# A change to a kernel

A Trainium2 kernel in Tile. Each change is traced through the code before it is run; then its result is given, and at the end why.

## The inputs

From the reference program:

~~~python
D_MODEL = 1024
BATCH = 1
SEQ = 1024
DEPTH = 1
RET_HEADS = 4
RET_DK = 256
RET_DV = 512
RET_CHUNK = 128
RET_QK_W = RET_HEADS * RET_DK
RET_V_W = RET_HEADS * RET_DV
ATT_GROUPS = ((128, 1), (512, 4), (2048, 16))
N_ATT_GROUPS = len(ATT_GROUPS)
ATT_HEADS_PER_GROUP = 4
ATT_HEAD_DIM = 128
ATT_GROUP_W = ATT_HEADS_PER_GROUP * ATT_HEAD_DIM
N_ATT_HEADS = N_ATT_GROUPS * ATT_HEADS_PER_GROUP
REL_BUCKETS = 32
REL_MAX_DIST = 2048
D_FF = 4 * D_MODEL
N_BRANCHES = 2
RMS_EPS = 1e-6
GN_EPS = 1e-5
ROPE_BASE = 10000.0
IN_SIZES = ([RET_QK_W, RET_QK_W, RET_V_W, RET_V_W]
            + [ATT_GROUP_W] * (3 * N_ATT_GROUPS)
            + [D_MODEL] * N_BRANCHES)
IN_COLS = sum(IN_SIZES)
IN_OFFSETS = [sum(IN_SIZES[:i + 1]) for i in range(len(IN_SIZES) - 1)]
kernel_name = "hybrid_retention_dilated_attn_block"
_drawn_inputs = setup_inputs
def setup_inputs(seed: int = 0) -> dict:
    key = jax.random.key(seed)
    ks = jax.random.split(key, 18)
    nrm = jax.random.normal
    f32 = jnp.float32
    return {
        "x": nrm(ks[0], (BATCH, SEQ, D_MODEL), f32),
        "c": nrm(ks[1], (BATCH, D_MODEL), f32),
        "w_ada": nrm(ks[2], (DEPTH, D_MODEL, 6 * D_MODEL), f32) * D_MODEL ** -0.5,
        "b_ada": nrm(ks[3], (DEPTH, 6 * D_MODEL), f32) * 0.02,
        "norm1_g": 1.0 + 0.02 * nrm(ks[4], (DEPTH, D_MODEL), f32),
        "w_in": nrm(ks[5], (DEPTH, D_MODEL, IN_COLS), f32) * D_MODEL ** -0.5,
        "rel_bias": nrm(ks[6], (REL_BUCKETS, N_ATT_HEADS), f32) * 0.5,
        "ret_gn_g": 1.0 + 0.02 * nrm(ks[7], (DEPTH, RET_V_W), f32),
        "ret_gn_b": 0.02 * nrm(ks[8], (DEPTH, RET_V_W), f32),
        "w_ret_out": nrm(ks[9], (DEPTH, RET_V_W, D_MODEL), f32) * RET_V_W ** -0.5,
        "w_att_out": nrm(ks[10], (DEPTH, ATT_GROUP_W, D_MODEL), f32) * ATT_GROUP_W ** -0.5,
        "w_o": nrm(ks[11], (DEPTH, D_MODEL, D_MODEL), f32) * D_MODEL ** -0.5,
        "norm2_g": 1.0 + 0.02 * nrm(ks[12], (DEPTH, D_MODEL), f32),
        "w_ff1": nrm(ks[13], (DEPTH, D_MODEL, D_FF), f32) * D_MODEL ** -0.5,
        "w_ff2": nrm(ks[14], (DEPTH, D_FF, D_MODEL), f32) * D_FF ** -0.5,
        "norm_f_g": 1.0 + 0.02 * nrm(ks[15], (D_MODEL,), f32),
    }
def setup_inputs(seed=0):
    import zlib
    import numpy as np
    out = dict(_drawn_inputs(seed))
    spreads = {}
    factors = {'norm1_g': 5.291,
     'ret_gn_g': 21.418,
     'ret_gn_b': 21.525,
     'norm2_g': 13.749,
     'norm_f_g': 21.063,
     'rel_bias': 14.762}
    for name, (base, spread) in spreads.items():
        noise = np.random.default_rng([zlib.crc32(name.encode()), seed]).standard_normal(out[name].shape)
        drawn = base * np.exp(spread * noise) if base else spread * noise
        out[name] = __import__('jax').numpy.asarray(drawn.astype(out[name].dtype))
    for name, factor in factors.items():
        out[name] = (out[name] * factor).astype(out[name].dtype)
    return out
~~~

## The kernel

This version passes the check below. Parts that the changes do not touch are left out, as marked.

~~~python
import itertools
import math
from contextlib import ExitStack
import numpy as np
import concourse.bass as bass
import concourse.tile as tile
from concourse import mybir
from concourse._compat import with_exitstack
F32 = mybir.dt.float32
F32R = mybir.dt.float32r
AF = mybir.ActivationFunctionType
ALU = mybir.AluOpType
AX = mybir.AxisListType
P = 128
# ... lines 15 to 44 left out
class Steps:
# ... lines 46 to 49 left out
    def mark(self):
        self.marks.append(sum(len(loads) for loads, _, _ in self.steps))
    def add(self, body, loads=(), manual=False):
        self.steps.append((list(loads), body, manual))
    def run(self, pre):
# ... lines 55 to 70 left out
        def prepare(s, room, only=False):
# ... lines 72 to 74 left out
            while len(results[s]) < len(loads):
# ... lines 76 to 80 left out
                elif only:
# ... lines 82 to 84 left out
                results[s].append(prep(raws.pop(state["used"])))
# ... lines 86 to 102 left out
                        room -= weights_of(t)
                        if len(results[t]) < len(self.steps[t][0]):
                            break
                body(*args)
@with_exitstack
def block_kernel(ctx, tc, io, stop=None, dbg=None):
    nc = tc.nc
    ctx.enter_context(tc.manual_schedule())
    def fv(t):
        return t.bitcast(F32)
    dram = ctx.enter_context(tc.tile_pool(name="dram", bufs=1, space=bass.MemoryType.DRAM))
    cst = ctx.enter_context(tc.tile_pool(name="cst", bufs=1))
    wraw = ctx.enter_context(tc.tile_pool(name="wraw", bufs=3))
    whl = ctx.enter_context(tc.tile_pool(name="whl", bufs=3))
    PS = {}
    def banks(single):
        if PS:
            PS["ctx"].close()
        PS["i"] = PS.get("i", 0) + 1
        PS["ctx"] = ExitStack()
        PS["p"] = PS["ctx"].enter_context(tc.tile_pool(name=f"psum{PS['i']}", bufs=2, space=bass.MemoryType.PSUM,
                                                       reuse_waits="tile"))
        PS["n"] = 8 if single else 4
    banks(True)
    def ps_mm(name):
        return PS["p"].tile([P, 2, 512], F32, tag="mm", bufs=2, name=name)
    def ps_s(name, shape=(P, 512)):
        return PS["p"].tile(list(shape), F32, tag="s", bufs=PS["n"], name=name)
    vec = cst.tile([P, VC_W], F32, name="vec")
    ct = cst.tile([P, CS_W], F32, name="ct")
    mods = cst.tile([P, 48], F32, name="mods")
    a1 = cst.tile([P, NK], F32, name="a1")
    a2 = cst.tile([P, NK], F32, name="a2")
    dsh = cst.tile([P, NK // 2], F32, name="dsh")
    pad = cst.tile([P, 2 * NK], F32, name="ng2")
    ng2 = pad[:, :NK]
    gnt = cst.tile([P, 64], F32, name="gnt")
    gnv = gnt[:, :32], gnt[:, 32:]
    ident = ct[:, CS_ID:CS_ID + P]
    ones = ct[:, CS_ONE:CS_ONE + 1]
    mhalf = ct[:, CS_MH:CS_MH + 8]
    SH1, SC1, G1, SH2, SC2, G2 = (8 * i for i in range(6))
    steps = Steps(nc, wraw, 3)
    def split_w(raw):
        hi = whl.tile([P, 1024], F32R, tag="wh", name=raw.name + "h")
        lo = whl.tile([P, 1024], F32R, tag="wl", name=raw.name + "l")
        nc.scalar.copy(hi, raw)
        nc.vector.tensor_sub(lo, raw, fv(hi))
        return hi, lo
    split_w.weight = True
    def mm3(outs, w, xs, first, last, skip=False):
        wh, wl = w
        for o, (xh, xl) in zip(outs, xs):
            nc.tensor.matmul(o, wl, xh, start=first, stop=False, skip_group_check=skip)
        for o, (xh, xl) in zip(outs, xs):
            nc.tensor.matmul(o, wh, xl, start=False, stop=False, skip_group_check=skip)
        for o, (xh, xl) in zip(outs, xs):
            nc.tensor.matmul(o, wh, xh, start=False, stop=last, skip_group_check=skip)
    def wk(w, k):
        return w[0][:, k * P:(k + 1) * P], w[1][:, k * P:(k + 1) * P]
    ORDER = ("11", "s1", "s3", "s2", "12", "22", "s4")
    OPERAND = {"11": "11", "12": "21", "s1": "t1", "s2": "t2", "s3": "t3", "22": "t4", "s4": "22"}
    BANK = {"11": 0, "12": 0, "s1": 1, "s4": 1, "s2": 2, "s3": 3, "22": 3}
    class Blocks:
        def __init__(self, name, operands, slots, kept, place, sums, temps, out):
# ... lines 168 to 174 stand in the diff
                b21, b22 = self.raw[q, 2][:, :512], self.raw[q, 2][:, 512:]
                if self.low and self.low[:2] == (q, {"s2": "s1", "s4": "s2"}.get(n)):
                    self.flush()
                if n[0] == "s":
                    if n == "s1":
                        self.s[q] = self.sums(f"{self.name}s{q}")
                    src = self.s[q][:, int(n == "s3")]
                    x, y = {"s1": (b21, b22), "s2": (src, b11), "s3": (b21, b11), "s4": (src, b12)}[n]
                    nc.vector.tensor_add(src, x, y)
                else:
                    src = {"11": b11, "12": b12, "22": b22}[n]
                kind = self.slots.pop(0)
                t = self.place(kind, f"{self.name}w{q}{n}")
                nc.scalar.copy(t[:, :512], src)
                self.flush()
                self.low = q, n, t, src
                self.w[q, n] = t, kind
        def flush(self):
            if self.low:
                _, _, t, src = self.low
                self.low = None
                nc.vector.tensor_sub(t[:, 512:], src, fv(t[:, :512]))
        def mm(self, q, n, ms=range(4)):
            if self.low and self.low[:2] == (q, n):
                self.flush()
            bank = BANK[n]
            ps = self.ps.setdefault(q, [None] * 4)
            if ps[bank] is None:
                ps[bank] = ps_s(f"{self.name}p{q}{bank}")
            t, kind = self.w[q, n]
            for m in ms:
                mm3([ps[bank]], (t[:, m * P:m * P + P], t[:, 512 + m * P:512 + m * P + P]), [self.x[OPERAND[n], m]],
                    m == 0 and n not in ("12", "s4", "22"), m == 3, True)
            if ms[-1] == 3 and self.kept(kind):
                self.slots.append(kind)
        def post(self, q, n):
            a, d, b, c = self.ps[q]
            if n == "11":
                self.t[q] = self.temps(f"{self.name}t{q}")
# ... lines 214 to 220 stand in the diff
            elif n == "12":
                self.out(q, "11", a)
            elif n == "22":
                self.out(q, "21", c, u)
            elif n == "s4":
                self.out(q, "12", u, d)
        def run(self, items, sums, before=lambda q, n: None, after=lambda q, n: None, ahead=()):
            items_ahead = lambda i: i + 1 < len(items) and items[i + 1][1] in ahead
            for i, (q, n) in enumerate(items):
                before(q, n)
                self.mm(q, n)
                if n in ahead:
                    self.post(q, n)
                while sums and len(self.slots) > 1:
# ... lines 235 to 241 stand in the diff
    right0 = r0.enter_context(tc.tile_pool(name="right0", bufs=1, side="right"))
    cb = right0.tile([P, 1024], F32, name="cb")
    hpool_ctx = ExitStack()
    hpool = hpool_ctx.enter_context(tc.tile_pool(name="hpool", bufs=1))
    hh = [hpool.tile([P, S], F32R, name=f"hh{k}") for k in range(NK)]
    hl = [hpool.tile([P, S], F32R, name=f"hl{k}") for k in range(NK)]
    def halves(h, l):
        return [(h[:, :512], l[:, :512]), (h[:, 512:], l[:, 512:])]
    hx = [halves(hh[k], hl[k]) for k in range(NK)]
    decay = right0.tile([P, H * C], F32, name="decay")
    cs = right0.tile([P, 2, S], F32, name="cossin")
    x_ctx = ExitStack()
    xpool = x_ctx.enter_context(tc.tile_pool(name="xpool", bufs=1, reuse_waits="tile"))
    def x4(name, dt=F32):
        return xpool.tile([P, 1024], dt, tag="x", bufs=26, name=name)
    xt = [x4(f"xt{k}") for k in range(NK)]
    rb1 = x4("rb1")
    onehot = [x4("onehot0"), x4("onehot1")]
    rows = [x4("rows"), onehot[1][:, 384:]]
    brow_d = [dram.tile([12, 384], F32, name=f"browd{g}") for g in range(3)]
    bias_d = [[dram.tile([P, 384], F32, name=f"biasd{g}_{a}") for a in range(4)] for g in range(3)]
    early = {}
    def early_load(k):
        for i in (SC1 + k, SH1 + k):
            early[i] = x4(f"em{i}")
            nc.sync.dma_start(early[i], io["w_ada"][i])
        nc.sync.dma_start(xt[k], io["xT"][k])
    def rstd_rows(acc, name, pool, meanwhile=None):
        nb = acc.shape[1] // P
        ss = ps_s(name + "ss")
        for b in range(nb):
            nc.tensor.matmul(ss[:, b:b + 1], acc[:, b * P:(b + 1) * P], ones, start=True, stop=True)
        if meanwhile:
            meanwhile()
        return rstd_of(ss[:, :nb], name, pool)
    def rstd_of(ss, name, pool):
        nb = ss.shape[1]
        rs = pool.tile([P, 8], F32, tag="rs", bufs=2, name=name + "rs")
        nc.vector.tensor_scalar(rs[:, :nb], ss, 1.0 / D, RMS_EPS, op0=ALU.mult, op1=ALU.add)
        nc.gpsimd.tensor_tensor(rs[:, :nb], rs[:, :nb], mhalf[:, :nb], op=ALU.pow)
        return rs
    def rstd_bcast(rs, b0, nb, name):
        rb = ps_s(name + "rb")
        for b in range(nb):
            nc.tensor.matmul(rb[:, b * P:(b + 1) * P], rs[:, b0 + b:b0 + b + 1].to_broadcast([P, P]),
                             ident, start=True, stop=True)
        return rb[:, :nb * P]
    bs1 = xpool.tile([P, NK], F32, name="bs1")
    rel = xpool.tile([P, 12], F32, name="rel")
    dsh1 = xpool.tile([P, NK // 2], F32, name="dsh1")
    ss1 = xpool.tile([P, NK], F32, name="ss1")
    first = {"lows": []}
    def bias_cut(t, g):
        return t[0][:, 384 * g:384 * g + 384] if g < 2 else t[1][:, :384]
    def startup(issue, prepare, limits):
        limits = iter(limits)
        first["release"] = lambda: issue(next(limits))
        crow, orow = x4("crow")[:1], x4("orow")[:1, :P]
        nc.vector.memset(rel[32:33], 1.0)
        nc.vector.memset(orow, 1.0)
        nc.sync.dma_start(crow, io["c"])
        xn = [x4(f"xn{b}") for b in range(NC)]
        for b in range(NC):
            nc.sync.dma_start(xn[b], io["x"][b])
            if b == 1:
# ... lines 307 to 334 left out
        first["lows"].pop(0)()
        mod1(1, (SH1,))
    def bias_rows(g):
# ... lines 338 to 340 left out
        nc.scalar.copy(r, ps)
# ... lines 342 to 411 left out
        shape, dt, bufs = R_SMALL[n]
# ... lines 413 to 416 left out
    yt_d = {n: dram.tile([P, 8, 512], F32, name=f"y{n}") for n in ("t1", "t2", "t3", "t4")}
    YB = ("11", "12", "21", "22")
    WN = ("11", "12", "22", "s1", "s2", "s3", "s4")
    wv_d = {n: [dram.tile([P, 1024], F32, name=f"wrv{n}{j}") for j in range(4)] for n in WN}
    ws_d = {n: [dram.tile([P, 1024], F32, name=f"wro{n}{j}") for j in range(4)] for n in WN}
    WB = {"s1": 2, "s3": 2, "11": 0, "12": 1, "22": 3}
    copies = [(d, src, n, j) for d, src in ((wv_d, "w_rv"), (ws_d, "w_ret_out"))
              for ns in (("s1", "s3"), ("11",), ("12",), ("22",)) for j in range(4) for n in ns]
    def copy_block():
        if copies:
            d, src, n, j = copies.pop(0)
            nc.sync.dma_start(d[n][j], io[src][WB[n], j])
            if n == "s3":
                quarter_sums(d, io[src], j)
    def quarter_sums(d, src, j):
        s1, s2, s3, s4 = (d[f"s{i}"][j] for i in (1, 2, 3, 4))
        def add(out, x):
            nc.gpsimd.dma_start(out, x, accum_op=ALU.add, max_dma_last_dim=8192)
        add(s1, src[3, j])
        add(s3, src[0, j])
        nc.gpsimd.dma_start(s2, s1)
        add(s2, src[0, j])
        nc.gpsimd.dma_start(s4, s2)
        add(s4, src[1, j])
# ... lines 441 to 448 left out
    def result_sums():
# ... lines 450 to 452 left out
        dma_sum(yt_d["t2"], yt_d["t1"], b22)
        dma_sum(yt_d["t4"], yt_d["t2"], b21)
# ... lines 455 to 458 left out
    def fetch(i):
# ... lines 460 to 462 left out
        elif i == 0:
# ... lines 464 to 477 left out
    def jit_qk(i):
# ... lines 479 to 484 left out
        nc.scalar.copy(t[:, 0], src)
        nc.gpsimd.tensor_sub(t[:, 1], src, fv(t[:, 0]))
        hd["j", i] = t
    def s_kt(i):
# ... lines 489 to 503 left out
        nc.scalar.copy(sm, ps[:, :C])
        nc.vector.tensor_add(sm, sm, ps[:, C:2 * C])
        nc.vector.tensor_mul(sm, sm, decay[:, h * C:(h + 1) * C])
        nc.scalar.copy(smh, sm)
# ... lines 508 to 515 left out
    def on_T(h, c):
        po = ps_s(f"oT{h}{c}", (P, 4, P))
        on = hd["o", h, c]
        if c == 0:
            hd["on", h] = [etile(f"on{h}{e}") for e in range(4)]
        for e in range(4):
            nc.tensor.transpose(po[:, e, :], on[:, e * P:(e + 1) * P], ident)
        for e in range(4):
            nc.scalar.copy(hd["on", h][e][:, c * C:(c + 1) * C], po[:, e, :])
# ... lines 525 to 535 left out
    def chunk(h, c, ahead, w=None):
# ... lines 537 to 551 left out
        if c < NC - 1:
            kh, kl = hd["k", g]
            for i in range(2):
                kv = ps_s(f"kv{h}{c}{i}")
                mm3([kv], (kh[:, i, :], kl[:, i, :]), [(vh, vl)], True, True)
                kvs.append(kv)
# ... lines 558 to 565 left out
        ahead(2)
# ... lines 567 to 574 left out
        if c < NC - 1:
            for i in range(2):
                nc.scalar.copy(sh[:, i, :], st[:, i, :])
# ... lines 578 to 592 left out
        on = p.tile([P, DV], F32, tag="on", bufs=1, name=f"onm{h}{c}")
# ... lines 594 to 606 left out
    def av_k(g, k, w):
# ... lines 608 to 621 left out
        for c in range(NC) if k == NK - 1 else ():
# ... lines 623 to 625 left out
            nc.scalar.copy(o, av[g][c])
            nc.sync.dma_start(va_d[g][c * C:(c + 1) * C], o)
    def split_first(raw):
        hi = whl.tile([P, 1024], F32R, tag="wh", name=raw.name + "h")
        lo = whl.tile([P, 1024], F32R, tag="wl", name=raw.name + "l")
        nc.scalar.copy(hi, raw)
        first["lows"].append(lambda: nc.vector.tensor_sub(lo, raw, fv(hi)))
        return hi, lo
    split_first.weight = True
    def av_first(kk):
        def body(ahead, w):
            for k in (2 * kk, 2 * kk + 1):
                if k == 0:
                    for j, rb in enumerate(first["rb"]):
                        nc.scalar.copy(rb1[:, 512 * j:512 * j + 512], rb)
                if k % 2 == 0:
                    ahead(1)
                if k + 1 < NK:
                    h1_mods(k + 1)
                    h1_scale(k + 1)
                    if first["lows"]:
                        first["lows"].pop(0)()
# ... lines 648 to 650 left out
                    elif k + 2 < NK:
# ... lines 652 to 681 left out
    for m in range(4):
# ... lines 683 to 685 left out
        XA["t4", m] = hh[2 * m][:, 512:], hl[2 * m][:, 512:]
    def sums_of_h(name):
        low = None
        for m in range(4):
# ... lines 690 to 696 left out
            elif name == "t3":
                r = e1
                nc.vector.scalar_tensor_tensor(r, e1, dsh1[:, m:m + 1], o1, op0=ALU.add, op1=ALU.subtract)
            elif name == "t2":
# ... lines 701 to 705 left out
            if name != "t4":
                t = x4(f"xa{name}{m}", F32R)
                XA[name, m] = t[:, :512], t[:, 512:]
            if low:
                nc.vector.tensor_sub(low[0], low[1], fv(low[2]))
            hi, lo = XA[name, m]
            nc.scalar.copy(hi, r)
            low = lo, r, hi
        nc.vector.tensor_sub(low[0], low[1], fv(low[2]))
    AB = {}
    ABW = io["w_av"]
    def avb_tile(n, part, name):
        if n in (2, 4, 6) or n > 11:
            return x4(name, F32R)
        return whl.tile([P, 1024], F32R, tag="w" + part, name=name)
# ... lines 721 to 730 left out
    def avb_sum(j, n):
# ... lines 732 to 734 left out
        avb_add(pairs_of(AB["s", j]), {"s1": "22", "s2": "11", "s4": "12"}[n], j)
    ABSEQ = ("11", "12", "s1", "s2", "s3", "22", "s4")
    def avb_fetch(i, j):
        n = ABSEQ[i]
        raw = AB["w", i, j] = cs[:, j] if n == "s3" else x4(f"abr{n}{j}")
        nc.sync.dma_start(pairs_of(raw), avb_src("21" if n == "s3" else "22", j))
        if n == "s3":
            avb_add(pairs_of(raw), "11", j)
    def avb_split(m, j=None):
        n = m if j is None else 2 * m + j
        sign = 1.0 if j is None else float(VPLAN[ABSEQ[m]][1])
        if j is not None and ABSEQ[m] in ("s1", "s2", "s4"):
# ... lines 747 to 756 left out
        if j is not None and ABSEQ[m] in ("s1", "s2"):
            avb_sum(j, {"s1": "s2", "s2": "s4"}[ABSEQ[m]])
# ... lines 759 to 774 left out
    def avb_post(i, p):
# ... lines 776 to 780 left out
        if n in ("11", "s2"):
            nc.scalar.copy(r1, ps)
# ... lines 783 to 788 left out
        elif n == "s3":
            nc.vector.tensor_sub(r2, r2, ps)
        elif n == "22":
# ... lines 792 to 794 left out
        blk = {"12": "11", "s4": "12", "s3": "22", "22": "21"}[n]
        c = p + 4 * (int(blk[1]) - 1)
        nc.sync.dma_start(va_d[int(blk[0])][c * C:(c + 1) * C], r1 if n == "s4" else r2)
    def av_blocks(ahead):
# ... lines 799 to 801 left out
        work = {(0, 0): [lambda: avb_split(2), lambda: avb_split(3)],
                (0, 1): [lambda: sums_of_h("t1")], (0, 2): [lambda: avb_split(2, 0)],
                (0, 3): [lambda: sums_of_h("t3")], (1, 0): [lambda: avb_split(2, 1)],
                (2, 0): [lambda: sums_of_h("t2")],
# ... lines 806 to 809 left out
                (3, 2): [lambda: sums_of_h("t4"), tables],
# ... lines 811 to 816 left out
                (5, 2): [lambda: a_load(1, 1), lambda: a_load(1, 2), lambda: BA.prep((0, "s3"))],
                (5, 3): [lambda: BA.prep((0, "s2"))]}
# ... lines 819 to 829 left out
    NA = len(PAIRS)
    OA = {}
    def a_load(q, part):
# ... lines 833 to 835 left out
        if q == 0 or q % 2 == 0 and part == 2:
            r = x4(f"wa{q}{part}")
        else:
            r = wraw.tile([P, 1024], F32, tag="raw", name=f"wa{q}{part}")
        nc.sync.dma_start(r, src[2 * i + part - 1])
        BA.raw[q, part] = r
# ... lines 842 to 849 left out
    def a_out(q, n, x, y=None):
# ... lines 851 to 858 left out
        elif pair[0] == "a" and pair[1] == 2:
# ... lines 860 to 868 left out
        if n in ("12", "21"):
            if pair[0] == "g":
                dst = gate_d[GATES[2 * pair[1] + i]]
            elif pair[0] == "a":
# ... lines 873 to 891 left out
    def queries_keys(ahead):
# ... lines 893 to 895 left out
        sums = [(q, n) for q in range(NA) for n in ORDER][4:]
        while len(BA.slots) > 1:
            BA.prep(sums.pop(0))
        def before(q, n):
            if n == ORDER[0] and q + 2 < NA:
                for part in (1, 2):
                    a_load(q + 2, part)
        turns = []
        def after(q, n):
            if n in ("s1", "s2", "12"):
# ... lines 906 to 910 left out
            if n == ORDER[-1] and PAIRS[q][0] == "r":
                while turns:
                    drain(turns.pop())
                turns.append(rotate(q))
            if q == NA - 1 and n in ("12", "s4"):
                v_load(n == "s4")
# ... lines 917 to 919 left out
        BA.run([(q, n) for q in range(NA) for n in ORDER], sums, before, after)
        while turns:
            drain(turns.pop())
        values(ahead)
    VPLAN = {"11": ("11", 1, "a"), "12": ("21", 1, "b"), "s1": ("t1", 1, "c"), "s2": ("t2", -1, "a"),
             "s3": ("t3", -1, "a"), "22": ("t4", -1, "a"), "s4": ("22", 1, "c")}
    VSEQ = [(hp, n) for hp in range(2) for n in VPLAN]
    V = {"post": []}
    def v_place(i, part, j):
        name = f"vw{part}{i}{j}"
        return whl.tile([P, 1024], F32R, tag="w" + part, name=name) if i % 3 == 1 and i < 13 else x4(name, F32R)
# ... lines 931 to 935 left out
    def v_w(i, j):
# ... lines 937 to 939 left out
        V["low", i, j] = lo, hi, sign
    def v_low(i, j):
        lo, hi, sign = V.pop(("low", i, j))
# ... lines 943 to 956 left out
    def v_post(i, p):
# ... lines 958 to 962 left out
        if n in ("11", "s2"):
            nc.scalar.copy(r1, ps)
# ... lines 965 to 969 left out
        if n != "s4" and i > len(VSEQ) - 4:
            t = x4(f"vo{i}{p}", F32R).rearrange("p (a b) -> p a b", a=2)
        elif n != "s4":
# ... lines 973 to 976 left out
        else:
            src, dst = {"12": (r1, r1), "s3": (r2, r2), "s4": (r1, r2)}[n]
            (nc.vector.tensor_sub if n == "s3" else nc.vector.tensor_add)(dst, src, ps)
            nc.scalar.copy(t[:, 0], dst)
            nc.vector.tensor_sub(t[:, 1], dst, fv(t[:, 0]))
        blk = {"12": "11", "s4": "12", "s3": "22", "22": "21"}[n]
        nc.sync.dma_start(v_d[2 * hp + int(blk[0]) - 1][:, p + 4 * (int(blk[1]) - 1)], fv(t))
    def values(ahead):
# ... lines 985 to 987 left out
        for i, (hp, n) in enumerate(VSEQ):
            if i + 2 <= last:
                v_load(i + 2)
            for p in range(4):
                v_mm(i, p)
                if V["post"]:
                    v_post(*V["post"].pop())
                V["post"].append((i, p))
# ... lines 996 to 1007 left out
                if i == last - 1 and p == 3:
                    ahead(2)
# ... lines 1010 to 1013 left out
        v_post(*V["post"].pop())
# ... lines 1015 to 1021 left out
    steps.add(av_blocks, manual=True)
    steps.add(queries_keys, manual=True)
    later_mods = [G1 + k for k in range(NK)] + [SH2 + k for k in range(NK)] + \
                 [SC2 + k for k in range(NK)] + [G2 + k for k in range(NK)]
    for h in range(H):
        for c in range(NC):
            steps.add((lambda h, c: lambda ahead, *w: chunk(h, c, ahead, *w))(h, c),
# ... lines 1029 to 1099 left out
    def k_split(pair, g, a, ps):
        hi, lo = ring(f"kh{pair}{g}{a}"), ring(f"kl{pair}{g}{a}")
        src, h_, l_ = by_blocks(ps, g), shaped(hi, g), shaped(lo, g)
        nc.scalar.copy(h_, src)
        nc.vector.tensor_sub(l_, src, fv(h_))
        A["k", g, a] = (hi, lo)
    def scores_gen(pair, g, a):
# ... lines 1107 to 1110 left out
        for bank in SB[g]:
# ... lines 1112 to 1114 left out
            for blk in bank:
# ... lines 1116 to 1118 left out
                cols.append((col, n))
                col += n
            n = cols[0][1]
            if all(x[1] == n for x in cols):
# ... lines 1123 to 1125 left out
                elif g == 1:
# ... lines 1127 to 1137 left out
    def scores_end(pair, g, a):
# ... lines 1139 to 1142 left out
        elif g == 1:
# ... lines 1144 to 1154 left out
    def v_rows(pair, g, j):
# ... lines 1156 to 1158 left out
        elif g == 1:
# ... lines 1160 to 1171 left out
    def v_split(pair, g):
        for j in range(2):
            lo = A["l", g, j]
            hi = v_tile(pair, g, j, "vh")
            nc.scalar.copy(hi, fv(lo))
# ... lines 1177 to 1183 left out
    def natural(t, g, x):
        if g == 0:
            ap = [[x, P], [P * x, 8], [1, x]]
        elif g == 1:
# ... lines 1188 to 1235 left out
    PT = {
# ... lines 1237 to 1241 left out
    def pv_tr(pair, g, a, bank):
# ... lines 1243 to 1249 left out
        nc.scalar.copy(ph[:, :n], pt[:, :n])
        nc.vector.tensor_sub(pl[:, :n], pt[:, :n], fv(ph[:, :n]))
        return ph, pl
    def pv_mm(g, a, bank, pt, acc, seen):
        ph, pl = pt
        runs = []
        for i, (q, half, k) in enumerate(bank):
            if runs and runs[-1][2] == k and q == runs[-1][1] + runs[-1][3] and q % 4 != 0:
                runs[-1][3] += 1
            else:
                runs.append([i, q, k, 1])
# ... lines 1261 to 1270 left out
    def pv_end(pair, g, a, acc):
        f = flat(acc)
        sumt = A["P", 0, a][:, :1024]
        if g == 0:
            nc.scalar.copy(sumt, f)
# ... lines 1276 to 1279 left out
        if g == 2:
# ... lines 1281 to 1283 left out
            nc.scalar.copy(ah, sumt)
            nc.vector.tensor_sub(al, sumt, fv(ah))
            A["att", h] = (ah, al)
    def pv(pair, *groups):
        items = [(g, a, bank) for g in groups for a in range(2) for bank in PT[g]]
        accs = {}
        queue = []
        def mm(g, a, bank, pt):
            if (g, a) not in accs:
                accs[g, a] = (ps_mm(f"pv{pair}{g}{a}"), set())
            pv_mm(g, a, bank, pt, *accs[g, a])
            if bank is PT[g][-1]:
                pv_end(pair, g, a, accs[g, a][0])
                return True
            return False
        for item in items:
            if item[2] is PT[item[0]][0]:
                del A["scaled", item[0], item[1]]
            queue.append((*item, pv_tr(pair, *item)))
            yield item is items[2]
            if len(queue) == 3:
                yield mm(*queue.pop(0))
        for item in queue:
            yield mm(*item)
# ... lines 1308 to 1319 left out
    def att_step(pair, i):
        g, a = combos[i]
        def body(*args):
# ... lines 1323 to 1329 left out
            elif pair == 0:
# ... lines 1331 to 1350 left out
    def cover_step(pair, n):
        i = COVER[pair][n]
        def body(*args):
# ... lines 1354 to 1363 left out
            elif n == 1:
                drain(at(gen, 4, lambda: v_split(pair, 0)))
            elif n == 2:
# ... lines 1367 to 1389 left out
    G = {}
    gate_ctx = ExitStack()
    mh_ctx = ExitStack()
    def gate_step(w):
# ... lines 1394 to 1398 left out
        G["p"] = gate_ctx.enter_context(tc.tile_pool(name="gates", bufs=1, side="right", reuse_waits="tile"))
        t = G["p"].tile([P, S], F32, tag="g1", bufs=8, name="g11")
        nc.scalar.activation(t, flat(ps), AF.Sigmoid)
        G[1, 1] = t
# ... lines 1403 to 1406 left out
        G[b, j] = G["p"].tile([P, S], F32, tag=f"g{b}", bufs=8, name=f"g{b}{j}")
        nc.sync.dma_start(G[b, j], gate_d[8 * b + j])
    steps.add(gate_step, [wsplit(io["w_gate"][len(COVER[0] + COVER[1])])])
    def open_mh():
        hpool_ctx.close()
        G["mh"] = mh_ctx.enter_context(tc.tile_pool(name="mh", bufs=1, reuse_waits="tile"))
        nc.vector.scalar_tensor_tensor(a2, mods[:, SC2:SC2 + NK], 1.0, vec[:, VC_N2:VC_N2 + NK],
                                       op0=ALU.add, op1=ALU.mult)
        G["mp"] = mh_ctx.enter_context(tc.tile_pool(name="mp", bufs=1, reuse_waits="tile"))
        sh = mods[:, SH2:SH2 + NK].rearrange("p (m j) -> p m j", j=2)
        nc.vector.tensor_sub(dsh, sh[:, :, 0], sh[:, :, 1])
    def mh(name):
        return G["mh"].tile([P, 512], F32R, tag="mh", bufs=32, name=name)
# ... lines 1420 to 1446 left out
    RPLAN = {"11": ("11", -1, "a"), "s1": ("t1", 1, "c"), "s2": ("t2", 1, "a"), "s4": ("22", 1, "c"),
             "s3": ("t3", -1, "a"), "12": ("21", 1, "b"), "22": ("t4", -1, "a")}
    RSEQ = [(n, c) for n in RPLAN for c in range(2)]
    Q = {"ps": {}, "post": [], "last": [], "todo": []}
    def r_x_load(i):
# ... lines 1452 to 1454 left out
        for m in range(4):
            Q["x", i, m] = mh(f"rl{i}{m}")
            nc.sync.dma_start(fv(Q["x", i, m]), src[:, 4 * c + m])
    def r_x(i, j):
        for m in (2 * j, 2 * j + 1):
            lo, hi, sign = Q["x", i, m], mh(f"rh{i}{m}"), float(RPLAN[RSEQ[i][0]][1])
# ... lines 1461 to 1463 left out
    def r_low(*now):
        Q["last"].append(now)
# ... lines 1466 to 1484 left out
    def r_place(i, part, s):
        name = f"rw{part}{i}{s}"
        if i == 0:
            return G["p"].tile([P, 1024], F32R, tag="g0", bufs=8, name=name)
        if i % 3 == 1:
            return whl.tile([P, 1024], F32R, tag="w" + part, name=name)
        return A["r1"].tile([P, 1024], F32R, tag="att", bufs=8, name=name)
    def r_w(i, s):
        lo, hi = Q["w", i, s], r_place(i, "h", s)
        nc.scalar.copy(hi, fv(lo))
# ... lines 1495 to 1506 left out
    def r_post(n, p):
# ... lines 1508 to 1515 left out
        dst = {"11": e[:, :512], "12": e[:, :512], "s2": e[:, 512:], "s4": e[:, 512:]}.get(n)
        if n[0] == "s" and n in ("s1", "s3"):
            dst = o[:, 512:]
        if n in ("11", "s1", "s2"):
            nc.scalar.copy(dst, ps)
        else:
            (nc.vector.tensor_add if n == "12" else nc.vector.tensor_sub)(dst, dst, ps)
    def r_gate_load(blk):
        for j in range(2):
            t = G["mp"].tile([P, 2, 512], F32, tag="rl", bufs=2, name=f"ga{blk}{j}")
# ... lines 1526 to 1540 left out
    def r_split(blk, p):
# ... lines 1542 to 1546 left out
        else:
            hi, lo = mh(f"mh{i}{hf}"), mh(f"ml{i}{hf}")
        nc.scalar.copy(hi, m)
        nc.vector.tensor_sub(lo, m, fv(hi))
        G["m", i, hf] = hi, lo
    DONE = {"s4": "12", "s3": "22", "12": "11"}
    def ret_out(ahead):
# ... lines 1554 to 1556 left out
        for i, (n, c) in enumerate(RSEQ):
# ... lines 1558 to 1564 left out
            for p in range(4):
                r_mm(i, p)
                if Q["post"]:
                    r_post(*Q["post"].pop())
                if c == 1:
                    Q["post"].append((n, p))
                if p < 2 and i + 1 < len(RSEQ):
                    r_w(i + 1, p)
                elif p > 1 and i + 2 < len(RSEQ):
# ... lines 1574 to 1578 left out
                if i == len(RSEQ) - 1:
# ... lines 1580 to 1584 left out
                    if p == 1:
                        ahead(1)
# ... lines 1587 to 1594 left out
    steps.add(ret_out, manual=True)
# ... lines 1596 to 1599 left out
    def norm_acc(x, f, key, pool):
        n = x.shape[1]
        if f == 0:
            acc = pool.tile([P, 512], F32, tag="nacc", bufs=2, name=f"acc{key}")[:, :n]
            nc.scalar.activation(acc, x, AF.Square)
            G["acc", key] = acc
        else:
            sq = pool.tile([P, 512], F32, tag="nsq", bufs=2, name=f"sq{key}{f}")[:, :n]
            nc.scalar.activation(sq, x, AF.Square)
            (nc.vector if f == 7 else nc.gpsimd).tensor_add(G["acc", key], G["acc", key], sq)
    def wo_step(hf, f):
        def body(w):
# ... lines 1612 to 1614 left out
            if hf == 0 and 0 < f < 5:
                w1_load((f - 1) % 2, 1 + (f - 1) // 2)
            if (hf, f) in EARLY:
                BF.prep(*EARLY[hf, f])
            if hf == 1 and f in (5, 6):
                w1_load(2, f - 4)
            hs = slice(512 * hf, 512 * hf + 512)
            ps = ps_s(f"wo{hf}{f}")
            ks = (0, 2, 4, 6, 1, 3, 5, 7)
            for k in ks:
                mm3([ps], wk(w, k), [G["m", k, hf]], k == 0, k == 7)
            if hf == 1 and f == 0:
                G["rs"] = rstd_rows(G["acc", "n20"], "n20", G["mp"])
            if hf == 1 and f == 1:
                G["rb"] = rstd_bcast(G["rs"], 0, 4, "n20")
            if hf == 1 and 1 < f < 7:
                h2_first(((0, 1), (2,), (3, 4), (5,), (6, 7))[f - 2])
            x = G["x1", f][:, hs]
            nc.vector.scalar_tensor_tensor(x, ps, mods[:, G1 + f:G1 + f + 1], x, op0=ALU.mult, op1=ALU.add)
            nc.sync.dma_start(x1_d[f][:, hs], x)
            norm_acc(x, f, f"n2{hf}", G["mp"])
        return body
    x1_d = [dram.tile([P, S], F32, name=f"x1d{f}") for f in range(8)]
    X = {}
    EARLY = {(0, 4): ((0, "11"), (1, "11")), (0, 5): ((0, "12"), (1, "12")), (0, 6): ((0, "s1"), (0, "s3")),
             (0, 7): ((1, "s1"), (1, "s3")), (1, 0): ((0, "s2"), (0, "s4")), (1, 1): ((1, "s2"), (1, "s4")),
             (1, 6): ((0, "22"),), (1, 7): ((1, "22"),)}
    def h2_first(ks):
        def low():
            k, t, lo, hi = G.pop("h2low")
            nc.vector.scalar_tensor_tensor(lo, t, mods[:, SH2 + k:SH2 + k + 1], fv(hi), op0=ALU.add, op1=ALU.subtract)
        for k in ks:
            t = G["x1", k][:, :512]
            nc.vector.scalar_tensor_tensor(t, t, a2[:, k:k + 1], G["rb"], op0=ALU.mult, op1=ALU.mult)
            hi, lo = mh(f"h2h{k}"), mh(f"h2l{k}")
            nc.scalar.activation(hi, t, AF.Identity, bias=mods[:, SH2 + k:SH2 + k + 1])
            X[("11", "21")[k % 2], k // 2] = (hi, lo)
            if "h2low" in G:
                low()
            G["h2low"] = (k, t, lo, hi)
        if ks[-1] == NK - 1:
            low()
    for hf in range(2):
        for f in range(8):
            steps.add(wo_step(hf, f), [wsplit(io["w_o"][f])])
    steps.mark()
    M = {}
    NQ = DFF // 256
    NS = 3
    a_d = {t: dram.tile([P, S], F32, name=f"ad{t}") for t in range(8 * NS, 2 * NQ)}
    xs_d = [dram.tile([P, 7, 4, 512], F32, name=f"xsd{c}") for c in range(NS)]
    def w1_load(q, part):
        if q < 2:
            t = G["p"].tile([P, 1024], F32, tag="g1", bufs=8, name=f"w1r{q}{part}")
        elif q < 3:
            t = wraw.tile([P, 1024], F32, tag="raw", name=f"w1r{q}{part}")
        else:
            t = G["p"].tile([P, 1024], F32, tag="g0", bufs=8, name=f"w1r{q}{part}")
        nc.sync.dma_start(t, io["w_ff1"][2 * q + part - 1])
        BF.raw[q, part] = t
    def f_place(kind, name):
        if kind[:3] == "att":
            return A["r1"].tile([P, 1024], F32R, tag="att", bufs=8, name=name)
        if kind == "g1":
            return G["p"].tile([P, 1024], F32R, tag="g1", bufs=8, name=name)
        return whl.tile([P, 1024], F32R, tag=kind, name=name)
    def f_sums(name):
        return G["mp"].tile([P, 2, 512], F32, tag="rl", bufs=2, name=name)
    def f_temps(name):
        return [G["mp"].tile([P, 512], F32, tag=t, bufs=2, name=name + t) for t in ("nsq", "h2t")]
    def f_out(q, n, x, y=None):
        if ("out", q) not in M:
            M["out", q] = [G["p"].tile([P, S], F32, tag="g0", bufs=8, name=f"a{2 * q + i}") for i in range(2)]
        i, t = int(n[0]) - 1, int(n[1]) - 1
        o = M["out", q][i][:, 512 * t:512 * t + 512]
        if y is None:
            nc.scalar.activation(o, x, AF.Relu)
        else:
            (nc.vector.tensor_add if n == "12" else nc.vector.tensor_sub)(o, x, y)
            nc.scalar.activation(o, o, AF.Relu)
        nc.scalar.activation(o, o, AF.Square)
        if n in ("12", "21"):
            r = M["out", q][i]
            if q >= 4 * NS:
                nc.sync.dma_start(a_d[2 * q + i], r)
            elif i == 0:
                nc.sync.dma_start(xs_d[q // 4][:, 0, q % 4], r[:, :512])
            else:
                nc.sync.dma_start(xs_d[q // 4][:, 1:3, q % 4], r.rearrange("p (t x) -> p t x", t=2))
    def a_sums(q, part):
        e, o = M["out", q]
        r = A["r1"].tile([P, 2, 512], F32, tag="att", bufs=8, name=f"as{q}{part}")
        if part == 0:
            nc.vector.tensor_sub(r[:, 0], e[:, :512], e[:, 512:])
            nc.vector.scalar_tensor_tensor(r[:, 1], r[:, 0], -1.0, o[:, 512:], op0=ALU.mult, op1=ALU.subtract)
            M["t2", q] = r[:, 1]
        else:
            nc.vector.tensor_sub(r[:, 0], o[:, 512:], e[:, 512:])
            nc.vector.scalar_tensor_tensor(r[:, 1], M.pop(("t2", q)), -1.0, o[:, :512], op0=ALU.mult,
                                           op1=ALU.subtract)
        nc.sync.dma_start(xs_d[q // 4][:, 3 + 2 * part:5 + 2 * part, q % 4], r)
    BF = Blocks("f", X, ["g1"] * 4 + ["att*"] * 4 + ["att"] * 2 + ["att*"] * 2 + ["wh", "wl"] * 3,
                lambda kind: kind in ("att", "wh", "wl"), f_place, f_sums, f_temps, f_out)
    def x_split(name, m, src, pool, tag, bufs, k=None):
        if tag == "mh":
            hi, lo = mh(f"x{name}{m}h"), mh(f"x{name}{m}l")
        else:
            t = pool.tile([P, 1024], F32R, tag=tag, bufs=bufs, name=f"x{name}{m}")
            hi, lo = t[:, :512], t[:, 512:]
        X[name, m] = hi, lo
        if k is None:
            nc.scalar.copy(hi, src)
            return lambda: nc.vector.tensor_sub(lo, src, fv(hi))
        sh = mods[:, SH2 + k:SH2 + k + 1]
        nc.scalar.activation(hi, src, AF.Identity, bias=sh)
        return lambda: nc.vector.scalar_tensor_tensor(lo, src, sh, fv(hi), op0=ALU.add, op1=ALU.subtract)
    def ff1(ahead):
        def t_(k, half):
            return G["x1", k][:, 512 * half:512 * half + 512]
        def norm(k):
            t = t_(k, 1)
            nc.vector.scalar_tensor_tensor(t, t, a2[:, k:k + 1], G["rb"], op0=ALU.mult, op1=ALU.mult)
        BF.mm(0, "11", range(3))
        G["rs"] = rstd_rows(G["acc", "n21"], "n21", G["mp"], lambda: BF.prep((2, "11"), (2, "s1")))
        BF.mm(0, "11", range(3, 4))
        BF.post(0, "11")
        BF.mm(1, "11", range(2))
        G["rb"] = rstd_bcast(G["rs"], 0, 4, "n21")
        BF.mm(1, "11", range(2, 4))
        BF.post(1, "11")
        BF.prep((2, "s3"))
        BF.mm(0, "12")
        BF.mm(1, "12")
        low = None
        for m in range(4):
            norm(2 * m)
            t1 = t_(2 * m, 0)
            nc.vector.tensor_sub(t1, t1, t_(2 * m, 1))
            if low:
                low()
            low = x_split("t1", m, t1, None, "mh", 32)
        norm(1)
# ... lines 1757 to 1820 stand in the diff
                a_sums(*late[q, n])
            if q == NQ - 2 and n in ("12", "22"):
                b_raw(0, "11", int(n == "22"))
            if q == NQ - 1:
                second_ahead(n)
        BF.run(items, sums[3:], before, after, ("s2",))
        x1_load(6, x1_d)
        x1_load(7, x1_d)
        b_x(1, 0)
        b_x(1, 1)
    PLAN = {"11": (0, "a", "11", 1), "s1": (3, "c", "22", -1), "s2": (4, "a", "12", 1), "s4": (2, "c", "12", 1),
            "s3": (5, "a", "22", -1), "12": (1, "b", "11", 1), "22": (6, "a", "21", -1)}
    SEQ = [(c, n) for c in range(NS) for n in PLAN]
    RAWS = [dict(zip(("11", "21", "22", "12"), t)) for t in
            (("raw raw", "raw rl", "rl wh", "wl wh"), ("wl wl", "wh raw", "raw raw", "rl rl"),
             ("wh wh", "wl wl", "wl wh", "rl rl"))]
    B = {"low": [], "ps": {}, "post": []}
    def b_tiles(name):
        return (G["p"].tile([P, S], F32R, tag="g1", bufs=8, name=name + "h"),
                A["r1"].tile([P, S], F32R, tag="att", bufs=8, name=name + "l"))
    def b_raw(c, b, s):
        tag = RAWS[c][b].split()[s]
        pool = {"raw": wraw, "rl": G["mp"]}.get(tag, whl)
        t = pool.tile([P, 1024], F32, tag=tag, bufs=2 if tag == "rl" else 3, name=f"w2r{c}{b}{s}")
        nc.sync.dma_start(t, io["w_ff2s"][(4 * c + ("11", "12", "21", "22").index(b)) * 2 + s])
        B[c, b, s] = t
    def b_flush():
        if B["low"]:
            lo, src, hi = B["low"].pop()
            nc.vector.tensor_sub(lo, src, fv(hi))
    def b_split(hi, lo, src):
        nc.scalar.copy(hi, src)
        b_flush()
        B["low"].append((lo, src, hi))
    def b_load(i):
        for j in range(2):
            if i < len(SEQ):
                c, n = SEQ[i]
                src = xs_d[c][:, PLAN[n][0], 2 * j:2 * j + 2].rearrange("p m x -> p (m x)")
            else:
                src = a_d[8 * NS + 2 * (i - len(SEQ)) + j]
            lo = A["r1"].tile([P, S], F32R, tag="att", bufs=8, name=f"b{i}{j}l")
            nc.sync.dma_start(fv(lo), src)
            B["x", i, j] = lo
    def b_x(i, j):
        lo = B["x", i, j]
        hi = G["p"].tile([P, S], F32R, tag="g1", bufs=8, name=f"b{i}{j}h")
        b_split(hi, lo, fv(lo))
        if i < len(SEQ):
            B["x", i, j] = [(hi[:, 512 * m:512 * m + 512], lo[:, 512 * m:512 * m + 512]) for m in range(2)]
        else:
            M["a", 8 * NS + 2 * (i - len(SEQ)) + j] = hi, lo
    def b_w(i, p):
        c, n = SEQ[i]
        b11, b12, b21, b22 = (B[c, b, p // 2][:, 512 * (p % 2):512 * (p % 2) + 512] if (c, b, p // 2) in B else None
                              for b in ("11", "12", "21", "22"))
        if n == "s1":
            B["s", p] = G["mh"].tile([P, 512], F32, tag="mh", bufs=32, name=f"w2s{c}{p}")
        if n == "s3":
            src = b21
            nc.vector.tensor_add(src, b21, b11)
        elif n[0] == "s":
            src = B["s", p]
            nc.vector.tensor_add(src, *{"s1": (b21, b22), "s2": (src, b11), "s4": (src, b12)}[n])
        else:
            src = {"11": b11, "12": b12, "22": b22}[n]
        hi, lo = mh(f"w2h{i}{p}"), mh(f"w2l{i}{p}")
# ... lines 1888 to 1904 left out
    def second_ahead(n):
# ... lines 1906 to 1909 left out
        elif n == "s1":
# ... lines 1911 to 1914 left out
        elif n == "s3":
# ... lines 1916 to 1918 left out
        elif n == "12":
            for p in range(4):
                b_w(1, p)
        elif n == "22":
            b_load(1)
    def ff2_blocks(ahead):
        for i, (c, n) in enumerate(SEQ):
# ... lines 1926 to 1931 left out
            if c + 1 < NS:
                for b in {"s3": ("11", "21"), "12": ("12",), "22": ("22",)}.get(n, ()):
# ... lines 1934 to 1937 left out
            for p in range(4):
# ... lines 1939 to 1943 left out
                if B["post"]:
                    b_post(*B["post"].pop())
                B["post"].append((i, p))
                if i == len(SEQ) - 1 and p == 1:
                    b_flush()
                    ahead(1)
        b_flush()
        b_post(*B["post"].pop())
    def a_prep(t):
        def prep(raw):
            hi, lo = b_tiles(f"a{t}")
            nc.scalar.copy(hi, raw)
# ... lines 1956 to 1971 left out
    def last_prep(j):
        def prep(raw):
            for f in range(2):
                src = raw[:, 512 * f:512 * f + 512]
                hi, lo = mh(f"wlh{j}{f}"), mh(f"wll{j}{f}")
                nc.scalar.copy(hi, src)
# ... lines 1978 to 1980 left out
    def ff2_last(r, j):
        t0, n = RUNS[r]
        hs = slice(t0, t0 + n)
        def body():
            for i in (2 * j, 2 * j + 1):
# ... lines 1986 to 1991 left out
                norm_acc(x, i, f"nf{r}", G["mp"])
# ... lines 1993 to 2009 left out
    def fin_rows(r):
        G["rs", r] = rstd_rows(G["acc", f"nf{r}"], f"nf{r}", G["mp"])
# ... lines 2012 to 2024 left out
    def staging(r, i):
        n = RUNS[r][1]
        if n == 512:
            t = G["mp"].tile([P, 1024], F32, tag="rl", bufs=2, name=f"out{r}{i}")
        else:
            t = G["mh"].tile([P, 512], F32, tag="mh", bufs=32, name=f"out{r}{i}")
        return t.rearrange("p (f t) -> p f t", f=2)
    nff = DFF // P
    steps.add(ff1, manual=True)
    steps.add(ff2_blocks, manual=True)
# ... lines 2035 to 2142 left out
def kernel(**inputs):
# ... lines 2144 to 2148 left out
    for name, a in packed.items():
# ... lines 2150 to 2157 left out
~~~

## The check

Each version is built for the chip and then run in the instruction-level simulator with its race detector on. The run must end, and the outputs must be finite and agree with the reference within bounds. A version can fail by a data race, a semaphore race, a deadlock, NaN or inf, wrong values, a read of memory that it has not written, or a refusal by the build. The simulator fills memory that was never written with NaN and refuses most reads of bytes that still belong to an earlier tile. Tile gives a tile its slot at its first write; tiles of one tag take their slots in the order in which the code first writes them, while other ready work may be reordered; a deadlock over slots is found when the kernel is built. The race detector takes semaphore waits and drains, with what follows from them, as order. Queue order serves between TensorE's matmuls and transposes, except in the row-tile case below; on another engine it does not order a compute instruction's write after an earlier compute instruction's read, whatever the distance. It also counts as data races, when nothing orders them, two engines on one PSUM bank and 32-partition quadrant, reads included; two matmuls from different row tiles of one tiling mode into one bank and quadrant; and two Pool instructions in which different Q7 cores both read or both write the same 16 partitions, the cores being counted from each operand's start partition. A wait on an engine's compute instruction covers its earlier compute instructions. Most reads of SBUF or PSUM bytes last written under another tensor's name are refused, padding included.

## Change 1, to the kernel above

~~~diff
--- before.py
+++ after.py
@@ -168,7 +168,7 @@
             self.name, self.x, self.slots, self.kept = name, operands, slots, kept
             self.place, self.sums, self.temps, self.out = place, sums, temps, out
             self.raw, self.w, self.ps, self.t, self.s = {}, {}, {}, {}, {}
-            self.low = None
+            self.low, self.held = None, set()
         def prep(self, *items):
             for q, n in items:
                 b11, b12 = self.raw[q, 1][:, :512], self.raw[q, 1][:, 512:]
@@ -214,7 +214,14 @@
                 nc.scalar.copy(self.t[q][0], a)
                 return
             u, v = self.t[q]
-            if n == "s2":
+            if n == "s1":
+                nc.scalar.copy(v, d)
+                self.held.add(q)
+            elif n == "s2" and q in self.held:
+                nc.vector.tensor_sub(u, u, b)
+                nc.vector.tensor_add(v, v, u)
+                self.out(q, "22", c, v)
+            elif n == "s2":
                 nc.vector.tensor_sub(u, u, b)
                 nc.vector.tensor_sub(v, c, u)
                 self.out(q, "22", v, d)
@@ -235,7 +242,7 @@
                     self.prep(sums.pop(0))
                 if not items_ahead(i):
                     self.flush()
-                if n not in ahead:
+                if n not in ahead and n != "s1":
                     self.post(q, n)
                 after(q, n)
     r0 = ExitStack()
@@ -1757,64 +1764,67 @@
         low()
         BF.mm(0, "s1")
         BF.mm(1, "s1")
-        lows = []
         for m in range(4):
             if m > 0:
                 norm(2 * m + 1)
-            lows.append(x_split("22", m, t_(2 * m + 1, 1), None, "mh", 32, 2 * m + 1))
+                low()
+            low = x_split("22", m, t_(2 * m + 1, 1), None, "mh", 32, 2 * m + 1)
+            if m % 2 == 0:
+                BF.post(m // 2, "s1")
+        for q in range(2):
+            BF.mm(q, "s4")
+        for m in range(4):
             t3 = t_(2 * m, 1)
             nc.vector.scalar_tensor_tensor(t3, t3, dsh[:, m:m + 1], t_(2 * m + 1, 1), op0=ALU.add, op1=ALU.subtract)
-            if m > 0:
-                low()
+            low()
             low = x_split("t3", m, t3, G["p"], "g1", 8)
-        def t2(m):
+        for q in range(2):
+            BF.mm(q, "s3")
+        for m in range(4):
             k = 2 * m + 1
             t = t_(k, 1)
-            lows[m]()
             nc.vector.scalar_tensor_tensor(t, t, mods[:, SH2 + k:SH2 + k + 1], t_(2 * m, 0), op0=ALU.add, op1=ALU.add)
-            return x_split("t2", m, t, G["p"], "g1", 8)
-        for m in range(4):
-            l = t2(m)
             low()
-            low = l
-            if m == 0:
-                BF.mm(0, "s3")
-                BF.mm(1, "s3")
-        low()
-        BF.mm(0, "s2")
-        BF.mm(1, "s2")
+            low = x_split("t2", m, t, G["p"], "g1", 8)
+        for q in range(2):
+            BF.mm(q, "s2")
         def t4(m):
             k = 2 * m + 1
             t = t_(k, 0)
             nc.vector.scalar_tensor_tensor(t, t, mods[:, SH2 + k:SH2 + k + 1], t_(k, 1), op0=ALU.add, op1=ALU.subtract)
             return x_split("t4", m, t, A["r1"], "att", 8)
-        low = t4(0)
+        l = t4(0)
+        low()
         BF.post(0, "s2")
+        l()
+        low = t4(1)
+        l = t4(2)
         low()
-        low = t4(1)
+        BF.post(0, "12")
         BF.post(1, "s2")
+        l()
+        low = t4(3)
+        BF.post(0, "s4")
         low()
-        low = t4(2)
-        l = t4(3)
-        low()
-        l()
+        BF.post(1, "12")
+        BF.post(1, "s4")
         for k in range(NK):
             del G["x1", k]
-        for q in (3, 4):
-            for part in (1, 2):
-                w1_load(q, part)
-        for q in range(2):
-            BF.post(q, "12")
+        for part in (1, 2):
+            w1_load(3, part)
         sums = [(q, n) for q in range(2, NQ) for n in ORDER]
-        items = [(q, n) for n in ("s4", "22") for q in range(2)] + sums
+        items = sums[:2] + [(0, "22"), (1, "22")] + sums[2:]
         def before(q, n):
+            if (q, n) == (2, "22"):
+                for part in (1, 2):
+                    w1_load(4, part)
             if q > 2 and n == ORDER[0] and q + 2 < NQ:
                 for part in (1, 2):
                     w1_load(q + 2, part)
             if q == NQ - 1 and n in ("s2", "12"):
                 for f in range(3):
                     x1_load(f + 3 * (n == "12"), x1_d)
-        late = {(0, "22"): (0, 0), (1, "22"): (1, 0), (2, "11"): (0, 1), (2, "12"): (1, 1)}
+        late = {(0, "22"): (0, 0), (1, "22"): (1, 0), (2, "s2"): (0, 1), (2, "12"): (1, 1)}
         late.update({(q + 1, n): (q, part) for q in range(2, 4 * NS) for part, n in enumerate(("11", "s1"))})
         def after(q, n):
             if (q, n) in late:
~~~

### Trace

1. The hunks, in order.
- Hunk 1: `Blocks` gains the Python set `held`; no buffer.
- Hunk 2: `post(q, "s1")` copies PSUM tile `d` (`BANK` 1) into temp `v`; a new `"s2"` branch uses `u`, `v`, `b`, `c`.
- Hunk 3: `run` skips `post` for `"s1"`.
- Hunk 4a: `ff1` reorders `x_split`, `low()`, `BF.mm` and `BF.post` for q = 0, 1; `"s4"` moves before `"s3"` and `"s2"`. It touches tags `mh` (32), `g1` (8), `att` (8), PSUM tag `s`, and `X`.
- Hunk 4b: `w1_load(4, ·)` moves into `before`; `items` and `late` change; tags `g0` (8), `att`, `wh`, `wl`.

2. Hunks 1 and 3. `post(q, "s1")` matched no branch before, so skipping it removes no instruction. Only q = 0, 1 of `BF` enter `held`; `BA` has its own set.

3. Algebra, with products P and `mm` starting fresh when `n not in ("12", "s4", "22")`. Old: u = P11 − Ps2; out22 = (Ps3 − u) − Ps1; out12 = u + (Ps1 + Ps4); out21 = (Ps3 + P22) − u; out11 = P11 + P12. New: `"s4"` is added into `d` early, so Ps1 is saved as v first. Then v = Ps1 + u, and `self.out(q, "22", c, v)` subtracts since n is not `"12"`: Ps3 − Ps1 − u, equal to the old value. `c` holds only Ps3, as `(q, "22")` comes later in `items`. `post(q, "s4")` follows `post(q, "s2")` for both q, so `u` is final. The copy from `d` is traced before `BF.mm(q, "s4")`, so Tile orders the matmul write after the ScalarE read.

4. Does `"s4"` with `start=False` still accumulate after that read? The Trainium skill, "PSUM — Partial Sum Buffer", states that ScalarE and VectorE leave the written-bits alone and that a synchronised read in mid-group is allowed. `d` is a whole bank of 512 fp32, and no other `start=True` matmul lands in it, so the bits from `"s1"` stand. Each VectorE instruction in the new branch takes at most one PSUM input (`b`, then `c`), which is legal.

5. Temp `v`, tag `h2t`, `bufs=2`: v0 and v1 are first written in that order by the `"s1"` copies and die at `post(q, "s2")`. v2 is written later in `run`. Two slots suffice.

6. Do the source halves hold the right values? `t3 = t_(2m,1) + dsh − t_(2m+1,1)` reads the odd half before the t2 loop overwrites it, as before. The low of `"22"` reads `t_(2m+1,1)` unmodified. `t4` reads `t_(k,1)` after t2 has rewritten it, also as before.

7. The `low` chain, loop `"22"`. m=0: `low` = L22_0. m=1: `low()` emits L22_0, `low` = L22_1. m=2 emits L22_1. m=3 emits L22_2, and `low` = L22_3 is left pending. The next lines are `for q in range(2): BF.mm(q, "s4")`. `OPERAND["s4"]` is `"22"`, and `mm` runs m over `range(4)` with `self.x["22", m]`. The first `low()` after the loop is inside the t3 loop, at m=0, after both `mm` calls.

8. Is the low half read in that `mm`? `mm3` issues `nc.tensor.matmul(o, wh, xl, start=False, ...)` with `xl` = `lo` of `X["22", 3]`. That tile is `mh("x223l")`, created in `x_split`, and its only writer is the returned lambda. In trace order the read comes before any write to the tile. Could `self.flush()` in `mm` supply the write? It handles `Blocks.low`, the weight halves, and not the local `low` of `ff1`. `mm`, `mm3` and `x_split` are printed whole and defer nothing but that returned lambda; `tc.manual_schedule()` does not move a later write ahead of a read. So the matmul at m=3 of `BF.mm(0, "s4")` reads `x223l` unwritten.

9. The old code kept clear of this: it placed `low()` directly before `BF.mm(0, "s1")` and `BF.mm(0, "s2")`, and `BF.mm(0, "s3")` came after the `low()` at m=0 of the t2 loop had emitted Lt3_3. The new code repeats the omission twice more. The t3 loop leaves Lt3_3 pending when `BF.mm(q, "s3")` reads `X["t3", 3]`, bytes `t[:, 512:]` of tile `xt33`, where only `hi` is written. The t2 loop leaves Lt2_3 pending when `BF.mm(q, "s2")` runs; it is emitted only after `l = t4(0)`.

10. How does the failure show? The `mh` tag has 32 slots and has already served 24 `m` halves and the `h2h`, `h2l`, `xt1` tiles, so any slot behind `x223l` was last written under another name. The check refuses such a read. For `xt33` the upper 512 columns likewise hold an earlier `g1` tile (gates, weights). Tile gives a slot at the first write, so the builder might object to a read of `x223l` before it has one; what it does is not among the printed lines, and the Trainium skill does not say. If it builds, the later `low()` is ordered after the matmul as a write after read, which makes no race and no cycle on its own.

11. Slots of `g1`. The first four `BF` weights, (0,11), (1,11), (0,12), (1,12), and the raws of q = 0, 1 take it; the raws die after the `"22"` preps, the weights after `BF.mm(1, "12")`. t3 and t2 need 8 tiles, exactly `bufs=8`, as in the old count.

12. Slots of `att`. Eight tiles: s1, s3 for two q (4), (0,s2), (0,s4), (1,s2), (1,s4). The `"22"` weights of q = 0, 1 and q=2's first three (`"11"`, `"s1"`, `"s3"`) sit in `wh`/`wl`. All eight `att` weights are now finished before `t4`, which takes 4. The two kept `"att"` kinds return earlier; `a_sums` takes up to two more. That is 8 at most.

13. PSUM. Tiles a, d, c, b for two q make 8 banks. `post(q, "12")` and `post(q, "s4")` free a and d (4 banks) and `"s2"` frees b before (2,"11") and (2,"s1") claim two, so `items` finds room.

14. `g0`. Live during `t4`: 8 `x1` tiles. `post(0, "s2")` first writes `out[0][1]` after `t4(0)`; x1[0] dies with Lt3_0 and t2(0), x1[1] with `l()` of t4(0). The even tiles die by the end of the t2 loop, giving four slots for the four `out` tiles. `w1_load(3)` takes 2 more, and `w1_load(4)` at (2,"22") precedes the q=4 preps. `late` keeps part 0 after `(q,"22")` and part 1 after part 0, so `M.pop(("t2", q))` succeeds.

15. Weighing. The algebra, the written-bits and the slot counts close. The read in step 8 is certain on every schedule and is met first, ahead of the two in step 9. The forecast is a refused read of bytes not written under that tile's name; a refusal at build or NaN is a less likely form of the same fault.

Verdict before the run: it reads memory that it has not written, or goes out of bounds (chance of passing: 3 in 100).

### Result

The version deadlocked.

~~~text
DeadlockException: Deadlock detected!
Tile ft2nsq_13300 (needed by I-13302, InstTensorCopy from kernel.py::214) is waiting for a slot of tag 'nsq' of pool 'mp' (bufs=2); all of that tag's slots are held by ft0nsq_12998, ft1nsq_13019.
If the tiles on a line above must be live at the same time, raise bufs= for their tag or give some of them another tag.
  line 2163, in kernel: with tile.TileContext(nc) as tc:
~~~

## Trying a fix

Tag `nsq` has `bufs=2`. ft2nsq, the `u` written at line 214 by `post(2, "11")`, waits while ft0nsq and ft1nsq hold both. The changed `items` puts `sums[:2]`, hence that post, before `(0, "22")` and `(1, "22")`, whose posts last read u0 and u1. The write therefore waits for readers placed behind it. The repair tried here places that post after `post(0, "22")`. Issuing the two q=2 products before `run` and posting in `after(0, "22")` keeps them ahead of `"22"`; a third buffer would need space that is not printed. Steps 7 to 9 rightly found a separate slip: the fourth low halves of `"22"`, `"t3"` and `"t2"` are written after `mm` reads them. Each `low()` must precede its product, once.

~~~diff
--- before.py
+++ after.py
@@ -1772,4 +1772,5 @@
             if m % 2 == 0:
                 BF.post(m // 2, "s1")
+        low()
         for q in range(2):
             BF.mm(q, "s4")
@@ -1777,6 +1778,8 @@
             t3 = t_(2 * m, 1)
             nc.vector.scalar_tensor_tensor(t3, t3, dsh[:, m:m + 1], t_(2 * m + 1, 1), op0=ALU.add, op1=ALU.subtract)
-            low()
+            if m > 0:
+                low()
             low = x_split("t3", m, t3, G["p"], "g1", 8)
+        low()
         for q in range(2):
             BF.mm(q, "s3")
@@ -1785,6 +1788,8 @@
             t = t_(k, 1)
             nc.vector.scalar_tensor_tensor(t, t, mods[:, SH2 + k:SH2 + k + 1], t_(2 * m, 0), op0=ALU.add, op1=ALU.add)
-            low()
+            if m > 0:
+                low()
             low = x_split("t2", m, t, G["p"], "g1", 8)
+        low()
         for q in range(2):
             BF.mm(q, "s2")
@@ -1795,5 +1800,4 @@
             return x_split("t4", m, t, A["r1"], "att", 8)
         l = t4(0)
-        low()
         BF.post(0, "s2")
         l()
@@ -1814,5 +1818,7 @@
             w1_load(3, part)
         sums = [(q, n) for q in range(2, NQ) for n in ORDER]
-        items = sums[:2] + [(0, "22"), (1, "22")] + sums[2:]
+        BF.mm(2, "11")
+        BF.mm(2, "s1")
+        items = [(0, "22"), (1, "22")] + sums[2:]
         def before(q, n):
             if (q, n) == (2, "22"):
@@ -1828,4 +1834,6 @@
         late.update({(q + 1, n): (q, part) for q in range(2, 4 * NS) for part, n in enumerate(("11", "s1"))})
         def after(q, n):
+            if (q, n) == (0, "22"):
+                BF.post(2, "11")
             if (q, n) in late:
                 a_sums(*late[q, n])
~~~

u0 is last read in `post(0, "22")`, so ft2nsq gets its slot, and u3 later follows u1. Every activation low half is now written once, before its product. PSUM holds c0, c1, a2 and d2 at the early products. Early kept slots let `prep` run up to `(3, "11")`; after `a_sums(1, 0)`, `att` holds four t4 tiles, two weights and two sums, exactly 8. That tight count and the left-out lines are the risk, but the counts close. Chance of passing: 80 in 100.

The patched version passed the check.

The run confirms that the moved post ends the slot wait and that the whole patch passes; the patched version was not run on a chip. The patch cures the fault and keeps both early products, giving up only the early post of (2,"11"). The `low()` hunks were not tested alone. By the printed lines, putting both `"22"` items first in `items` would also end the wait over `nsq`; that order was not run.

## Why change 1 failed

The rule comes from the message: tiles of one tag that must be live together need that many slots, or another tag. Before the change, `items` put both `"22"` posts ahead of (2,"11"), so each `u` had its last read before a third was written.

A low half also has to be written before its product reads it. Each old product stood behind the `low()` that it needed. No run showed this second fault's effect.

On a chip. The build stops while the instructions are being ordered, so no program exists and nothing reaches a chip.

The trace in hindsight. Step 5 counted one of the two temps: "Temp `v`, tag `h2t`, `bufs=2` ... Two slots suffice." No step counted `u` and its tag `nsq`, and step 1 left that tag out of its list for hunk 4b. The trace checked the new `items` order against PSUM, `att`, `g0` and `late`, not against the temps, although step 3 had already written out21 = (Ps3 + P22) − u and noted that `(q, "22")` comes later in `items`.

Step 15 is therefore false twice. "The slot counts close" covered an incomplete list. Its forecast of a refused read failed too: "is met first" ranks that read only against the two in step 9, and a slot deadlock is found at build, before any read is simulated.

Step 14 says "Live during `t4`: 8 `x1` tiles", but its own later sentence frees the four even tiles by then. Step 12 says that `a_sums` "takes up to two more" `att` tiles, but three are live together: `a_sums(0, 1)` at (2,"s2") writes a new tile while it reads the tile of `a_sums(0, 0)`, and the tile of `a_sums(1, 0)` still waits for (2,"12"). The patched version has the same `late`, so this miscount is not the fault. Steps 7 to 9 hold; the way of failing that step 10 expects was not seen in a run.

To carry over. When a change moves the first item of a new block ahead of the last items of earlier blocks, list every tag those blocks allocate, temps included, and count the tiles live between first write and last read against `bufs`. A slot deadlock found at build comes before any fault that needs a run.
